# A change to a kernel

A Trainium2 kernel in raw Bass. Each change is traced through the code before it is run; then its result is given, and at the end why.

## The inputs

From the reference program:

~~~python
D_MODEL = 1024
BATCH = 1
SEQ = 256
DEPTH = 1
CTX_LEN = 256
GRID_W = 64
POOL_WINDOWS = (2, 4, 8, 16)
POOL_GROUPS = len(POOL_WINDOWS)
POOL_GROUP_DIM = 128
POOL_WIDTH = POOL_GROUPS * POOL_GROUP_DIM
GLA_HEADS = 4
GLA_DK = D_MODEL // 2
GLA_DV = D_MODEL
GLA_HK = GLA_DK // GLA_HEADS
GLA_HV = GLA_DV // GLA_HEADS
GLA_GATE_RANK = 16
GLA_GATE_NORMALIZER = 16.0
GLA_CHUNK = 64
N_BRANCHES = 2
IN_WIDTHS = (POOL_WIDTH, GLA_DK, GLA_DK, GLA_DV, GLA_DV, N_BRANCHES * D_MODEL, 2 * GLA_GATE_RANK)
IN_SPLITS = tuple(int(s) for s in np.cumsum(IN_WIDTHS)[:-1])
D_IN = int(sum(IN_WIDTHS))
N_GROUPS = 4
EXPERTS_PER_GROUP = 8
N_EXPERTS = N_GROUPS * EXPERTS_PER_GROUP
TOP_K_IN_GROUP = 2
D_EXPERT = D_MODEL // 2
MOD_CHUNKS = 6
EPS = 1e-6
DEPTH_2 = 2
CHUNK = 64
RMS_EPS = 1e-6
DN_WIDTH = D_MODEL // 2
DN_DHEAD = 128
DN_HEADS = DN_WIDTH // DN_DHEAD
DN_CONV = 4
SA_WIDTH = D_MODEL // 4
SA_DHEAD = 64
SA_HEADS = SA_WIDTH // SA_DHEAD
SA_DKV = SA_DHEAD
IDX_HEADS = 4
def setup_inputs(seed=0):
    out = dict(first_inputs(seed))
    for name, value in second_inputs(seed + 1).items():
        if name != "x":
            out[name + "_2"] = value
    return out
def setup_inputs(seed=0):
    import zlib
    import numpy as np
    out = dict(_drawn_inputs(seed))
    spreads = {}
    factors = {'router_grp_b': 8.0,
     'router_exp_b': 4.342,
     'hg_lb_2': 8.0,
     'hg_norm_2': 10.397,
     'gla_onorm_g': 2.914,
     'dn_norm_2': 5.892,
     'g_ffn_post_2': 3.044}
    for name, (base, spread) in spreads.items():
        noise = np.random.default_rng([zlib.crc32(name.encode()), seed]).standard_normal(out[name].shape)
        drawn = base * np.exp(spread * noise) if base else spread * noise
        out[name] = jnp.asarray(drawn.astype(out[name].dtype))
    for name, factor in factors.items():
        out[name] = (out[name] * factor).astype(out[name].dtype)
    return out
~~~

## The kernel

This version passes the check below. Parts that the changes do not touch are left out, as marked.

~~~python
from contextlib import ExitStack
import numpy as np
import concourse.bass as bass
from concourse import mybir
ALU = mybir.AluOpType
ACT = mybir.ActivationFunctionType
F32 = mybir.dt.float32
I32 = mybir.dt.int32
AX = mybir.AxisListType
P = 128
D = 1024
T = 256
# ... lines 13 to 45 left out
FFT = D_FF // P
FFN_CONV = 3
LAYERS = 2
# ... lines 49 to 53 left out
PER_LAYER = {
    "decay_exps": 4,
    "qkv_steps": 3, "l2_ready": 1,
    "dt_steps": 3,
    "AT_ready": 1, "B_ready": 12, "DT_arg": 1, "Gc_ready": 1, "MT_ready": 1, "Sh_ready": 1, "X0T_ready": 2,
    "conv_ready": 3, "down_first": 8, "first_copied": 8, "gated_sums": 16, "fg_ready": 1, "g_ready": 1,
    "gated": 11, "gelu_ready": 11, "gx_ready": 2, "h_ready3": 32, "hg_args": 1, "hg_exp": 4, "kdec_ready": 1,
    "kvb_ready": 6, "oa_ready": 1, "mixer_squares": 2, "oam_ready": 2, "oc_ready": 1,
# ... lines 62 to 68 stand in the diff
         "held_copied": 6 + 4 * len(SEVEN), "fourth_read": 10}
def constants():
    i = np.arange(P)
    r, c = i[:, None], i[None, :]
    same = (r // CH) == (c // CH)
    parts = {
# ... lines 75 to 78 left out
        "one": np.ones((P, 1)),
# ... lines 80 to 92 left out
    for w in (2, 4, 8, 16):
        cnt.append(1.0 / (np.minimum(g + w // 2, GRID_W) - np.maximum(g - w // 2, 0)))
# ... lines 95 to 97 left out
    for tt in range(TT):
        q = (tt * P + i)[:, None] // CH
        adm.append(np.where(t[None, :] // CH <= q, 0.0, -BIG))
# ... lines 101 to 130 left out
def build(nc, W, out):
    offs, _ = constants()
    ctx = ExitStack()
    with ctx:
# ... lines 135 to 155 left out
        xT = sb("xT", [P, KT, T])
# ... lines 157 to 170 left out
        PS = ctx.enter_context(nc.psum_tensor("PS", [P, 8, 512], F32))
# ... lines 172 to 187 left out
        psum_free = [sem(f"psum_free{b}") for b in range(8)]
        bank_uses = [0] * 8
        units_done = [0]
        def S(name):
            return sem(name)
# ... lines 193 to 195 left out
            def bank(self, pe, key):
                b = self.banks[len(self.at) % len(self.banks)]
                if bank_uses[b]:
                    pe.wait_ge(psum_free[b], bank_uses[b])
                bank_uses[b] += 1
                units_done[0] += 1
                self.at[(self.layer, key)] = (units_done[0], b, bank_uses[b])
                return b
# ... lines 204 to 210 left out
            def read(self, eng, key):
                u, b, _ = self.at[(self.layer, key)]
                eng.wait_ge(psum_full, u)
                return b
            def place(self, key):
                return self.at[(self.layer, key)][1]
            def freed(self, eng, key):
                _, b, use = self.at[(self.layer, key)]
                eng.wait_ge(psum_free[b], use)
        ph1, ph2, ph3 = Phase(range(1, 8)), Phase(range(4, 8)), Phase([4, 5, 6, 7, 0, 1, 2, 3])
        def th(t):
            return slice(t * P, (t + 1) * P)
        def due(name, n=1):
            return PER_LAYER[name] * ph3.layer + n + AHEAD.get(name, 0)
# ... lines 225 to 447 left out
        gated = A3.view[:, 4096:4096 + FFT * T].rearrange("p (f t) -> p f t", f=FFT)
# ... lines 449 to 452 left out
        part = A3.view[:, 16640:16640 + 1024].rearrange("p (n t i c) -> p n t i c", n=2, t=TT, i=2)
        pairs_at = A3.view[:, 17664:17664 + 256].rearrange("p (k c) -> p k c", k=2)
        rsb = A3.view[:, 14336:14336 + 2048]
        tsum = A3.view[:, 17920:17920 + 2048].rearrange("p (n k c) -> p n k c", n=4, k=4)
# ... lines 457 to 467 stand in the diff
                      ("three", LAST_UP), ("six", "d0"), ("seven", "d0"), ("three", "d0")]
        for s in range(1, DOWN_SUMMED):
            order += [(n, f"d{s}") for n in ("one", "two", "four", "five", "six", "seven", "three")]
        order[-7:] = [(n, f"d{DOWN_SUMMED - 1}") for n in ("one", "two", "six", "seven", "four", "five", "three")]
        product_at = {step: n + 1 for n, step in enumerate(order)}
# ... lines 473 to 480 left out
        xtok = A3.view[:, 20480:20480 + D]
# ... lines 482 to 491 left out
        for name, n in ROWS_A:
            PARAMS.append((rowsA[at:at + n, :], W[name].rearrange(
# ... lines 494 to 496 left out
        for l in range(LAYERS):
# ... lines 498 to 532 left out
        for n, after in enumerate((("u", 0), ("gate", 0), ("gate", 1), ("gate", 3))):
# ... lines 534 to 580 left out
        where3 = {(n, j): i for i, (n, j, _) in enumerate(SL3)}
# ... lines 582 to 585 left out
        last_unit3 = {}
# ... lines 587 to 593 left out
        def _(pe):
# ... lines 595 to 678 left out
            def seven_project(name, j):
                key = (name, j)
                raw, rows = lambda v, k: seven_quarter(key, v, k), lambda k, t: seven_rows(name, k, t)
                def summed(n):
                    pe.wait_ge(S("weights_summed"), seven_sums(key, n))
                    return seven_weights[key][n - 1]
                def tokens(n):
                    pe.wait_ge(S("tokens_summed"), seven_token_sums(key, n))
                    return seven_tokens[name][n - 1]
                def product(b, w4, b4, first=False, end=False):
# ... lines 689 to 692 left out
                    last.then_inc(S("sum_products"), 1)
# ... lines 694 to 699 left out
                pe.wait_ge(S("held_copied"), seven_held(key, 1))
# ... lines 701 to 704 left out
                pe.wait_ge(S("held_copied"), seven_held(key, 2))
                product(b_a, w4, b4)
                w4 = summed(4)
                pe.wait_ge(S("held_copied"), seven_held(key, 3))
                product(b_d, w4, rows(1, 1), end=True)
                b4 = tokens(4)
                pe.wait_ge(S("held_copied"), seven_held(key, 4))
# ... lines 712 to 735 left out
            def v_product(bank, tokens, weights, first=False, end=False, waits=lambda t: None, ts=range(TT)):
                for t in ts:
# ... lines 738 to 742 left out
                    last.then_inc(S("sum_products"), 1)
            def sums_made(n):
                pe.wait_ge(S("weights_summed"), n)
# ... lines 746 to 840 left out
                tiles(ph1, ("gate", h // 2, h % 2), [(slice(i * T, (i + 1) * T),
                                                      lambda k, f=2 * (h % 2) + i: w[:, k, f * P:(f + 1) * P], hx)
                                                     for i in range(2)], KT)
# ... lines 844 to 948 left out
            out_steps("three")
# ... lines 950 to 1168 left out
            def half_sums(b, n, t, count):
                for i in range(2):
                    pe.wait_ge(S("part_sums"), count + i)
                    last = mm(PS[:, b, n * P:(n + 1) * P], C("ones"), part[:, n, t, i, :], start=(i == 0), stop=(i == 1))
                last.then_inc(S("summed") if n else psum_full, 1)
            def turn(key, parts):
                b = ph3.bank(pe, key)
                for i, v in enumerate(parts):
                    last = nc.tensor.transpose(PS[:, b, i * P:(i + 1) * P], v, C("ident"))
                last.then_inc(psum_full, 1)
            for l in range(LAYERS):
# ... lines 1180 to 1241 left out
                if l == 0:
                    b = ph3.bank(pe, "x2_sums")
                    for t in range(TT):
                        for i in range(2):
                            pe.wait_ge(S("part_sums"), 2 * t + i + 1)
# ... lines 1247 to 1471 left out
                def mixers(k):
                    if k == 6 and not waited:
                        pe.wait_ge(S("oc_ready"), due("oc_ready", 1))
                        waited.append(k)
# ... lines 1476 to 1490 left out
                out_unit(1, 0, lambda: half_sums(bs, 0, 0, due("part_sums", 1)))
                out_unit(1, 1, lambda: half_sums(bs, 1, 0, due("part_sums", 3)))
                bs1 = ph3.bank(pe, ("middle_sums", 1))
                for j in range(2):
                    last_unit3[where3[("out", j)]] = ("out", 1, j)
                second = [when_ready(lambda k, t=t: (("h_ready3", due("h_ready3", (2 + t) * KT + k + 1)),),
                                     lambda k, t=t: hT[:, k, th(t)]) for t in range(TT)]
                def up_slab(j):
                    slab3("up", j)
                    return ring[:, where3[("up", j)] % 3, :].rearrange("p (v k n) -> p v k n", v=2, k=KT)
                def up_part(b, j, v, t):
                    w2 = up_slab(j)
                    for i in range(2):
                        for k in range(KT):
                            last = mm(PS[:, b, i * T + t * P:i * T + (t + 1) * P], w2[:, v, k, th(i)], second[t](k),
# ... lines 1506 to 1528 stand in the diff
                    m = j - FIRST_SUMMED
                    pe.wait_ge(S("weights_summed"), due("weights_summed", 4 * m + n))
                    return wsum[:, m % 3, n - 1, :].rearrange("p (k c) -> p k c", k=4)
                def product(b, w4, b4, first=False, end=False):
                    for i in range(2):
                        for k in range(4):
                            last = mm(PS[:, b, th(i)], w4[:, k, th(i)], b4[:, k, :], start=(first and i == 0 and k == 0),
                                      stop=(end and i == 1 and k == 3), skip_group_check=True)
                    last.then_inc(S("sum_products"), 1)
                def one_and_two(j):
                    b = ph3.hold(pe, ("A", j))
# ... lines 1540 to 1545 stand in the diff
                def five_and_six(j):
                    b = ph3.hold(pe, ("D", j))
                    w4 = summed(j, 1)
                    if j == FIRST_SUMMED:
                        pe.wait_ge(S("tokens_summed"), due("tokens_summed", 4))
                    product(b, w4, tsum[:, 0], first=True)
                    w4 = summed(j, 2)
                    pe.wait_ge(S("held_copied"), held_due(j, 1))
                    product(ph3.place(("A", j)), w4, tsum[:, 1])
                def four(j):
                    pe.wait_ge(S("fourth_read"), due("fourth_read", j - FIRST_SUMMED + 1))
                    product(ph3.place(("A", j)), raw(j, 1, 1), tsum[:, 3], end=True)
                def three(j):
# ... lines 1559 to 1565 stand in the diff
                    if j > FIRST_SUMMED:
                        four(j - 1)
                        three(j - 1)
                def down_quarter(s, v, k):
                    return slab3("down", s, 4, D)[:, 2 * k:2 * k + 2, 512 * v:512 * (v + 1)]
                def down_summed(s, n):
                    m = LAST_UP - FIRST_SUMMED + 1 + s
                    pe.wait_ge(S("weights_summed"), due("weights_summed", 4 * m + n))
                    return wsum[:, m % 3, n - 1, :].rearrange("p (k c) -> p k c", k=2)
                def down_tokens(s, n):
                    pe.wait_ge(S("gated_sums"), due("gated_sums", 4 * s + n))
                    return tokens_at[s][:, n - 1]
                def down_product(name, s):
                    if s == 0:
                        ph3.hold(pe, ("down", name))
                    if name in ("one", "two"):
                        pe.wait_ge(S("gated"), due("gated", 2 * s + 2))
                        k = ("one", "two").index(name)
                        w4, b4 = down_quarter(s, 0, k), gated[:, 4 * s + 2 * k:4 * s + 2 * k + 2, th(0)]
                    elif name == "four":
                        w4, b4 = down_quarter(s, 1, 1), down_tokens(s, 4)
                    elif name == "three":
                        w4, b4 = down_summed(s, 4), gated[:, 4 * s + 2:4 * s + 4, th(1)]
                    else:
                        n = ("five", "six", "seven").index(name) + 1
# ... lines 1591 to 1596 left out
                    last.then_inc(S("sum_products"), 1)
                for name, s in order[[n for n, _ in enumerate(order) if order[n] == ("one", "d0")][0]:]:
                    if s == LAST_UP:
                        {"seven": seven, "four": four, "three": three}[name](s)
# ... lines 1601 to 1603 left out
                pe.wait_ge(S("gated"), due("gated", FFT // 2))
# ... lines 1605 to 1612 left out
                def out_turned(t, g, b):
                    pe.wait_ge(S("x_new"), due("x_new", 5 + 2 * t + g))
# ... lines 1615 to 1651 left out
        def _(sp):
            early = offs["one"][0] + 1
            sp.dma_start(cst[:, 0:early], W["consts"][:, 0:early]).then_inc(consts_in, 16)
# ... lines 1655 to 1675 left out
            for i, (name, j, src) in enumerate(SL1[1:], 1):
                if i < 3:
                    sp.wait_ge(S("mod_read"), 2 * i)
                else:
                    if i == 3:
                        sp.dma_start(cst[:, early:], W["consts"][:, early:]).then_inc(consts_in, 16)
# ... lines 1682 to 1688 left out
                    if SL1[i - 3][0] == "v":
                        sp.wait_ge(S("sum_products"), 14 if SL1[i - 3][1] else 4)
                        sp.wait_ge(S("weights_summed"), 4)
                    elif SL1[i - 3][0:2] in SEVEN:
                        sp.wait_ge(S("sum_products"), seven_products(SL1[i - 3][0:2], 7))
                        sp.wait_ge(S("weights_summed"), seven_sums(SL1[i - 3][0:2], 4))
# ... lines 1695 to 1723 left out
            sp.wait_ge(S("sum_products"), seven_products(("gbr", 1), 7))
            fetch(3, *first[3])
            for i in range(len(SL1) - 3, len(SL1)):
                if SL1[i][0] == "wo":
                    sp.wait_ge(S("sum_products"), out_product("four", SL1[i][1]))
                    sp.wait_ge(S("weights_summed"), out_sums(SL1[i][1], 4))
                else:
                    sp.wait_ge(S("weights_summed"), seven_sums(SL1[i][0:2], 4))
# ... lines 1732 to 1823 left out
            for l in range(LAYERS):
                ph3.layer = l
                for i, (name, j, parts) in enumerate(SL3):
# ... lines 1827 to 1830 left out
                    if l or i >= 3:
# ... lines 1832 to 1835 left out
                        elif SL3[before][0] == "up":
                            n = SL3[before][1] - FIRST_SUMMED + 1
                            sp.wait_ge(S("sum_products"), products_due("four", SL3[before][1]))
                            sp.wait_ge(S("weights_summed"), due("weights_summed", 4 * n))
                        elif SL3[before][1] < DOWN_SUMMED:
                            sp.wait_ge(S("sum_products"), products_due("four", f"d{SL3[before][1]}"))
                            sp.wait_ge(S("weights_summed"),
# ... lines 1843 to 1862 left out
        def _(act):
# ... lines 1864 to 1966 left out
            for g in range(2):
                b = ph1.read(act, ("u", 0, g))
                A(hboth[:, 2 * g:2 * g + 2, 0:T], PS[:, b, :].rearrange("p (h t) -> p h t", h=2),
                  ACT.Copy).then_inc(psum_free[b], 1)
            for d in range(2):
                for hp in range(2):
                    b = ph1.read(act, ("s0", d, hp))
                    A(s0[:, d, 2 * hp:2 * hp + 2, :], PS[:, b, :].rearrange("p (h v) -> p h v", h=2),
                      ACT.Copy).then_inc(psum_free[b], 1)
# ... lines 1976 to 1989 left out
            def seven_copies(key):
                n = SEVEN.index(key)
                for m, (bank, product, dst) in enumerate((("A", 1, seven_place(key, 0, 0)), ("A", 3, seven_place(key, 0, 1)),
# ... lines 1993 to 1995 left out
                    act.wait_ge(S("sum_products"), seven_products(key, product))
                    A(dst, pair_of_tiles(ph1.place((bank, key))), ACT.Copy).then_inc(S("held_copied"), 1)
            for j in (2, 3):
# ... lines 1999 to 2004 left out
                act.wait_ge(S("sum_products"), seven_products(unit, 7))
# ... lines 2006 to 2012 left out
            def squares_of_x1(t):
                for j in range(2):
                    act.wait_ge(S("x1_new"), 2 * t + j + 1)
                    A(h2n[:, 4 * j:4 * j + 4, th(t)], xT[:, 4 * j:4 * j + 4, th(t)], ACT.Square).then_inc(S("sq2"), 1)
# ... lines 2017 to 2022 left out
            def by_token_out(t, g):
                b = ph2.read(act, ("h2t", t, g))
                A(h2t[:, t, :].rearrange("p (k q) -> p q k", k=KT)[:, g * 64:(g + 1) * 64, :],
                  PS[:, b, :].rearrange("p (q k) -> p q k", k=KT), ACT.Copy).then_inc(psum_free[b], 1)
# ... lines 2027 to 2041 left out
            def gathered_low(i):
                act.wait_ge(S("gathered"), act.snap(i * 2 - 1))
                A(hg[:, 0:4, :], PS[:, 6, :].rearrange("p (k s) -> p k s", k=4), ACT.Copy).then_inc(S("hg_lo"), 1)
            def visit(i, m):
# ... lines 2046 to 2049 left out
                A(hid.rearrange("p f s -> p (f s)"), PS[:, 4, :], ACT.Copy).then_inc(S("hid_ready"), 1)
                act.wait_ge(S("y_half"), i)
                A(ytok[:, 0:512], PS[:, 6, :], ACT.Copy).then_inc(S("y_lo"), 1)
            def small_visit(i, m, h, more=True):
# ... lines 2054 to 2059 left out
                A(hid_few.rearrange("p f s -> p (f s)"), PS[:, 4, 0:256], ACT.Copy).then_inc(S("hid_ready"), 1)
                act.wait_ge(S("y_half"), i)
                A(ytok[rows, 0:512], PS[rows, 6, :], ACT.Copy).then_inc(S("y_lo"), 1)
# ... lines 2063 to 2074 left out
            for t in range(TT):
                for i in range(2):
                    act.wait_ge(S("x2_new"), 2 * t + i + 1)
                    A(sc3[:, 4 * i:4 * i + 4, th(t)], xT[:, 4 * i:4 * i + 4, th(t)], ACT.Square).then_inc(S("sq3"), 1)
# ... lines 2079 to 2086 left out
            for l in range(LAYERS):
# ... lines 2088 to 2108 left out
                A(kbb[high, :], PS[low, b, 0:T], ACT.Copy).then_inc(psum_free[b], 1)
# ... lines 2110 to 2113 left out
                A(vtk, by_token[:, :, 0:SAD], ACT.Copy).then_inc(psum_free[b], 1)
# ... lines 2115 to 2128 left out
                A(eRc, eRc, ACT.Ln, bias=C("one")).then_inc(S("dt_steps"), 1)
# ... lines 2130 to 2138 left out
                for q_ in range(2):
                    act.wait_ge(S("conv_ready"), due("conv_ready", q_ + 1))
                    four = slice(4 * q_, 4 * q_ + 4)
                    link(A(cs[:, four, :], cs[:, four, :], ACT.Silu))
                    A(sc3[:, four, :], cs[:, four, :], ACT.Square).then_inc(S("qkv_steps"), 1)
# ... lines 2144 to 2158 left out
                A(cit, PS[:, b, :].rearrange("p (t n) -> p t n", t=TT), ACT.Copy).then_inc(psum_free[b], 1)
                z4 = lambda v, g: v[:, 2 * g:2 * g + 2].rearrange("p h t c -> p (h t c)")
                for lv in range(1, 6):
                    for g in range(2):
                        b = ph3.read(act, ("Z", lv, g))
                        A(z4(Z, g), PS[:, b, 0:4 * CH], ACT.Copy).then_inc(psum_free[b], 1)
                    if lv == 3:
                        for i in range(SAH):
                            b = ph3.read(act, ("pt", i))
                            A(pT[:, i], v2(PS[:, b, :]), ACT.Copy).then_inc(psum_free[b], 1)
                    if lv == 4:
                        evac("ob", cat[:, 4:6, :])
                for t in range(TT):
                    b = ph3.read(act, ("u0", t))
                    A(u[:, t].rearrange("p h c -> p (h c)"), PS[:, b, :], ACT.Copy).then_inc(psum_free[b], 1)
# ... lines 2174 to 2188 left out
                A(kdt, PS[:, b, :].rearrange("p (t n) -> p t n", t=TT), ACT.Copy).then_inc(psum_free[b], 1)
# ... lines 2190 to 2207 left out
                def squares_of_x(n, t):
                    for i in range(2):
                        act.wait_ge(S("x_new"), due("x_new", n + i))
                        A(sc3[:, 4 * i:4 * i + 4, th(t)], xT[:, 4 * i:4 * i + 4, th(t)], ACT.Square)\
# ... lines 2212 to 2231 left out
                squares_of(("out", 1, 1), 1, slice(4, 8))
                half_root("middle_sums", 0, 1)
                squares_of_x(3, 1)
                half_root("middle_sums", 1, 1, 2)
                nc.scalar.preload_act_table_set("gelu_apprx_tanh_and_others")
                def gelu(j):
                    A(gcv[:, j % 2, 0:2, :], gcv[:, j % 2, 0:2, :], ACT.Gelu_apprx_tanh).then_inc(S("gelu_ready"), 1)
                if l + 1 == LAYERS:
                    for g in range(2):
# ... lines 2241 to 2249 stand in the diff
                                scale=ffn_tap(FFN_CONV - 1, FFT * v + 2 * m + i))
                    ins.then_inc(S("tapped"), 1)
                for j in range(FIRST_SUMMED, FFT // 2 + 2):
                    m = j - 2
                    if m >= FIRST_SUMMED:
                        ph3.freed(act, ("D", m))
                        first_taps(m, 0)
                    def hold(n, step, at):
                        act.wait_ge(S("sum_products"), products_due(step, j))
# ... lines 2259 to 2264 stand in the diff
                    if j < FFT // 2:
                        hold(1, "five", "D")
                        hold(2, "six", "A")
                    if FIRST_SUMMED < j <= FFT // 2:
                        act.wait_ge(S("sum_products"), products_due("four", j - 1))
                        b = ph3.place(("A", j - 1))
# ... lines 2271 to 2277 stand in the diff
                act.wait_ge(S("sum_products"), products_due("one", f"d{DOWN_SUMMED - 1}"))
                b = ph3.place(("down", "one"))
                A(first_part, PS[:, b, :], ACT.Copy).then_inc(psum_free[b], 1)
                for g in range(4):
                    squares_of_down(g, 0)
                half_root("end_sums", 0, 0, 0, l + 1 == LAYERS)
                if l + 1 < LAYERS:
                    squares_of_x(5, 0)
                    half_root("end_sums", 1, 0, 3)
                for g in range(4):
                    if g == 3 and l + 1 == LAYERS:
                        b = ph3.read(act, ("xo", 0, 1))
                        A(outt[:, 0, 512:1024], PS[:, b, :], ACT.Copy).then_inc(psum_free[b], 1)
# ... lines 2291 to 2293 left out
                if l + 1 < LAYERS:
# ... lines 2295 to 2301 left out
        def _(dve):
# ... lines 2303 to 2372 left out
            def v_weight_sum(n, a, b, op):
                if n % 2:
                    dve.wait_ge(S("weights_summed"), n)
                V.tensor_tensor(v_weights[n], a, b, op).then_inc(S("weights_summed"), 1)
            for h in range(GH):
# ... lines 2378 to 2387 left out
                elif h == 2:
                    v_weight_sum(2, v_quarter(1, 1), v_quarter(0, 1), ALU.subtract)
                    dve.wait_ge(S("weights_summed"), 2)
                    v_weight_sum(3, v_quarter(1, 0), v_weights[1], ALU.subtract)
            def v_token_sum(n, a, b, op):
                V.tensor_tensor(v_tokens[n], a, b, op).then_inc(S("tokens_summed"), 1)
            def v_added(bank, at, held, tile, j, frees, ts=range(TT)):
                for t in ts:
                    dve.wait_ge(S("held_copied"), held + t)
                    dve.wait_ge(S("sum_products"), at + t)
# ... lines 2398 to 2400 left out
                    ins.then_inc(psum_free[b] if frees else S("fourth_read"), 1)
            v_token_sum(0, h_quarter(1, 0), h_quarter(1, 1), ALU.add)
            dve.wait_ge(S("tokens_summed"), 1)
# ... lines 2404 to 2408 left out
            dve.wait_ge(S("sum_products"), 6)
            dve.wait_ge(S("tokens_summed"), 2)
# ... lines 2411 to 2492 left out
            def seven_weight_sums(key, ns):
                i, to = where1[key], seven_weights[key]
                (a11, a12), (a21, a22) = [[seven_quarter(key, v, k) for k in range(2)] for v in range(2)]
                for n in ns:
                    if n == 1:
                        dve.wait_ge(wl[i % 3], before1[i % 3] + 16 * (i // 3 + 1))
                    elif n % 2 == 0:
                        dve.wait_ge(S("weights_summed"), seven_sums(key, n - 1))
                    a, b_, op = ((a21, a22, ALU.add), (to[0], a11, ALU.subtract), (a11, a21, ALU.subtract),
                                 (a12, to[1], ALU.subtract))[n - 1]
                    V.tensor_tensor(to[n - 1], a, b_, op).then_inc(S("weights_summed"), 1)
            def seven_tokens_summed(key, ns):
                name, to = key[0], seven_tokens[key[0]]
                for n in ns:
                    if n % 2 == 0:
                        dve.wait_ge(S("tokens_summed"), seven_token_sums(key, n - 1))
                    a, b_ = ((seven_rows(name, 0, 1), seven_rows(name, 0, 0)), (seven_rows(name, 1, 1), to[0]),
                             (seven_rows(name, 1, 1), seven_rows(name, 0, 1)), (seven_rows(name, 1, 0), to[1]))[n - 1]
                    V.tensor_tensor(to[n - 1], a, b_, ALU.subtract).then_inc(S("tokens_summed"), 1)
            def seven_added(key):
                for bank, v, t, held, product in (("B", 0, 0, 1, 2), (None, 1, 1, 4, 0), ("D", 0, 1, 2, 6)):
                    place = seven_place(key, v, t)
                    dve.wait_ge(S("held_copied"), seven_held(key, held))
                    if bank:
                        dve.wait_ge(S("sum_products"), seven_products(key, product))
# ... lines 2518 to 2626 left out
                    V.tensor_tensor(to[n - 1], a, b_, op).then_inc(S("weights_summed"), 1)
# ... lines 2628 to 2632 left out
                V.tensor_tensor(out_tokens[n - 1], a, b_, ALU.subtract).then_inc(S("tokens_summed"), 1)
# ... lines 2634 to 2827 left out
            def four(i0, m, following):
# ... lines 2829 to 2876 left out
            for l in range(LAYERS):
# ... lines 2878 to 3157 left out
                def add_normed(n, name, t, src, frees):
                    dve.wait_ge(S("rs_ready"), due("rs_ready", n))
                    for i in range(2):
# ... lines 3161 to 3167 left out
                        V.tensor_tensor(xT[:, 4 * i:4 * i + 4, th(t)], xT[:, 4 * i:4 * i + 4, th(t)],
                                        fT[:, 4 * i:4 * i + 4, th(t)], ALU.add).then_inc(S("x_new"), 1)
                if l == 0:
                    dve.wait_ge(S("x3_ready"), 1)
                def part_sums(n, t, name, counts, src):
                    for i in range(2):
                        dve.wait_ge(S(name), due(name, counts[i]))
                        V.tensor_reduce(part[:, n, t, i, :], src[:, 4 * i:4 * i + 4, th(t)].rearrange("p k c -> p c k"),
                                        AX.X, ALU.add).then_inc(S("part_sums"), 1)
                for t in range(TT):
                    part_sums(0, t, "sq_f", (2 * t + 1, 2 * t + 2), fsq)
                    add_normed(2 * t + 1, "g_mix_post_2", t, lambda k: PS[:, ph3.place(("out", t, k // 4)), th(k % 4)],
                               lambda k: ("out", t, k // 4) if k % 4 == 3 else None)
                    part_sums(1, t, "sq_x2", (2 * t + 1, 2 * t + 2), sc3)
                    dve.wait_ge(S("x_new"), due("x_new", 2 * t + 2))
                    dve.wait_ge(S("rs_ready"), due("rs_ready", 2 * t + 2))
                    norm("g_ffn_pre_2", t, l)
                def gate(j):
                    dve.wait_ge(S("gelu_ready"), due("gelu_ready", j + 1))
                    V.tensor_tensor(gated[:, 2 * j:2 * j + 2, :], gcv[:, j % 2, 0:2, :], gcv[:, j % 2, 2:4, :], ALU.mult)\
                        .then_inc(S("gated"), 1)
                def up_conv(j, v, srcs):
                    return conv([gcv[:, j % 2, 2 * v + i, :] for i in range(2)], srcs,
                                [[ffn_tap(q_, FFT * v + 2 * j + i) for q_ in range(FFN_CONV)] for i in range(2)])[-1]
                def weight_sum(j, n):
                    m = j - FIRST_SUMMED
                    i = where3[("up", j)] if j <= LAST_UP else where3[("down", j - LAST_UP - 1)]
                    if j <= LAST_UP:
                        quarter = ring[:, i % 3, :].rearrange("p (v k q) -> p v k q", v=2, k=2)
                        (a11, a12), (a21, a22) = [[quarter[:, v, k, :] for k in range(2)] for v in range(2)]
                        to = [wsum[:, m % 3, q_, :] for q_ in range(4)]
                    else:
                        quarter = slot(i, 4).rearrange("p (k a) (v c) -> p v k a c", k=2, v=2)
                        (a11, a12), (a21, a22) = [[quarter[:, v, k] for k in range(2)] for v in range(2)]
                        to = [wsum[:, m % 3, q_, :].rearrange("p (a c) -> p a c", a=2) for q_ in range(4)]
                    if n == 1:
                        dve.wait_ge(ll[i % 3], total3[i % 3] * l + loads3[i])
                        if m >= 3:
                            before = j - 3 if j - 3 <= LAST_UP else f"d{j - 4 - LAST_UP}"
                            dve.wait_ge(S("sum_products"), products_due("three", before))
                    elif n % 2 == 0:
                        dve.wait_ge(S("weights_summed"), due("weights_summed", 4 * m + n - 1))
# ... lines 3210 to 3226 stand in the diff
                def later_taps(m, v):
                    dsts, srcs = [[w[:, m % 2, 2 * v + i, :] for i in range(2)] for w in (gcv, upc)]
                    for d in range(1, FFN_CONV):
                        for dst, src, w in zip(dsts, srcs, taps_of(m, v)):
                            ins = V.scalar_tensor_tensor(dst[:, d:], src[:, 0:T - d], w[FFN_CONV - 1 - d], dst[:, d:],
# ... lines 3232 to 3235 left out
                for j in range(FIRST_SUMMED, FFT // 2 + 2):
                    m = j - 2
                    if m >= FIRST_SUMMED:
                        dve.wait_ge(S("held_copied"), held_due(m, 3))
                        dve.wait_ge(S("sum_products"), products_due("three", m))
                        b = ph3.place(("D", m))
                        V.tensor_tensor(upc[:, m % 2, 0:2, th(1)], held[:, 2, m % 2], two(b), ALU.add).then_inc(psum_free[b], 1)
                        dve.wait_ge(S("tapped"), due("tapped", 2 * (m - FIRST_SUMMED) + 1))
                        link(later_taps(m, 1))
                        dve.wait_ge(S("tapped"), due("tapped", 2 * (m - FIRST_SUMMED) + 2))
                        later_taps(m, 0).then_inc(S("value_conv"), 1)
                    if j < FFT // 2:
                        weight_sum(j, 3)
                        if m >= FIRST_SUMMED:
                            dve.wait_ge(S("value_conv"), due("value_conv", m - FIRST_SUMMED + 1))
                        dve.wait_ge(S("held_copied"), held_due(j, 1))
                        dve.wait_ge(S("sum_products"), products_due("two", j))
# ... lines 3253 to 3258 stand in the diff
                        V.tensor_tensor(upc[:, (j - 1) % 2, 2:4, th(1)], held[:, 1, (j - 1) % 2],
                                        two(ph3.place(("A", j - 1))), ALU.add).then_inc(S("fourth_read"), 1)
                    if m >= FIRST_SUMMED:
                        gate(m)
                    if j < FFT // 2:
                        weight_sum(j, 4)
                    if j < LAST_UP:
                        weight_sum(j + 1, 1)
                        weight_sum(j + 1, 2)
                    elif j <= LAST_UP + 1:
                        for n in range(1, 5):
                            weight_sum(j + 1, n)
                for s in range(2, DOWN_SUMMED):
                    for n in range(1, 5):
                        weight_sum(LAST_UP + 1 + s, n)
                per = 2 if l + 1 < LAYERS else 1
                part_of = lambda v, t: down_part_of[:, t, 4 * v:4 * v + 4, :]
                four_tiles = lambda w: w.rearrange("p (k c) -> p k c", k=4)
                def gathered(out, other, name, frees=True):
                    dve.wait_ge(S("sum_products"), products_due(name, f"d{DOWN_SUMMED - 1}"))
# ... lines 3279 to 3284 left out
                dve.wait_ge(S("gated"), due("gated", LAST_UP + 1))
                ph3.freed(dve, ("down", "one"))
                gathered(part_of(0, 0), four_tiles(first_part), "two")
                gathered(four_tiles(U2), four_tiles(first_part), "six")
                ph3.freed(dve, ("down", "six"))
                gathered(four_tiles(U3), four_tiles(U2), "seven")
                ph3.freed(dve, ("down", "seven"))
                gathered(part_of(1, 0), four_tiles(U3), "four")
                gathered(four_tiles(U4), four_tiles(U2), "five", False)
                gathered(part_of(1, 1), four_tiles(U3), "five")
                gathered(part_of(0, 1), four_tiles(U4), "three")
# ... lines 3296 to 3311 left out
                for t in range(TT if l + 1 < LAYERS else 1):
                    end_of_layer(t)
                    if l + 1 < LAYERS:
                        part_sums(1, t, "sq_x2", (2 * t + 5, 2 * t + 6), sc3)
                        dve.wait_ge(S("x_new"), due("x_new", 2 * t + 6))
# ... lines 3317 to 3337 left out
            for g in range(2):
                dve.wait_ge(S("f_turned"), g + 1)
                V.scalar_tensor_tensor(outt[:, 1, 512 * g:512 * (g + 1)], PS[:, ph3.place(("ft", g)), :], rcol,
                                       xtok[:, 512 * g:512 * (g + 1)], ALU.mult, ALU.add).then_inc(S("out_copied"), 1)
        @block.gpsimd
        def _(pool):
# ... lines 3344 to 3375 left out
            for t in range(TT):
                for i in range(2):
# ... lines 3378 to 3381 left out
                    pool.sem_inc(S("part_sums"), 1)
            for l in range(LAYERS):
# ... lines 3384 to 3409 left out
                def sum_tokens():
                    pool.wait_ge(S("h_ready3"), due("h_ready3", 4 * KT))
                    b11, b12, b21, b22 = [hT[:, 4 * k:4 * k + 4, th(t)] for k in range(2) for t in range(2)]
                    nc.gpsimd.tensor_tensor(tsum[:, 0], b12, b11, ALU.subtract).then_inc(S("tokens_summed"), 1)
                    pool.wait_ge(S("tokens_summed"), due("tokens_summed", 1))
                    nc.gpsimd.tensor_tensor(tsum[:, 1], b22, tsum[:, 0], ALU.subtract).then_inc(S("tokens_summed"), 1)
                    nc.gpsimd.tensor_tensor(tsum[:, 2], b22, b12, ALU.subtract).then_inc(S("tokens_summed"), 1)
                    pool.wait_ge(S("tokens_summed"), due("tokens_summed", 2))
                    nc.gpsimd.tensor_tensor(tsum[:, 3], b21, tsum[:, 1], ALU.subtract).then_inc(S("tokens_summed"), 1)
# ... lines 3419 to 3430 left out
                for s in range(DOWN_SUMMED):
                    pool.wait_ge(S("gated"), due("gated", 2 * s + 2))
                    if s in (1, 2):
                        pool.wait_ge(S("sum_products"), products_due("four", LAST_UP))
                    elif s == 3:
                        pool.wait_ge(S("sum_products"), products_due("three", LAST_UP))
# ... lines 3437 to 3460 left out
~~~

## The check

Each version is built for the chip and then run in the instruction-level simulator with its race detector on. The run must end, and the outputs must be finite and agree with the reference within bounds. A version can fail by a data race, a semaphore race, a deadlock, NaN or inf, wrong values, a read of memory that it has not written, or a refusal by the build. The simulator fills memory that was never written with NaN and refuses most reads of bytes that still belong to an earlier tile.

## Change 1, to the kernel above

~~~diff
--- before.py
+++ after.py
@@ -62,7 +62,7 @@
     "p_arg": 2, "p_exp": 2, "part_sums": 16, "p_ready": 2, "qdec2_ready": 1, "qdec_ready": 1, "qk_levels": 4,
     "qk_normed": 2, "relu_used": 4, "rs_ready": 8, "sq_f": 12, "sq_x2": 8, "summed": 4,
     "x_new": 8, "zt_ready": 1,
-    "weights_summed": 52, "tapped": 18, "tokens_summed": 4, "sum_products": 91, "held_copied": 27, "fourth_read": 9, "value_conv": 9,
+    "weights_summed": 56, "tapped": 20, "tokens_summed": 4, "sum_products": 98, "held_copied": 30, "fourth_read": 10, "value_conv": 10,
 }
 SEVEN = (("gate", 2), ("gate", 3), ("gbr", 0), ("gbr", 1))
 AHEAD = {"part_sums": 2 * TT, "sum_products": 28 + 7 * len(SEVEN), "weights_summed": 12 + 4 * len(SEVEN), "tokens_summed": 16,
@@ -457,11 +457,14 @@
         held = A3.view[:, 14336:14336 + 1536].rearrange("p (n b i c) -> p n b i c", n=3, b=2, i=2)
         upc = cat.rearrange("p k t -> p (k t)").rearrange("p (b j t) -> p b j t", b=2, j=4)
         wsum = ringflat[:, 3 * SLAB:].rearrange("p (b n q) -> p b n q", b=3, n=4)
-        FIRST_SUMMED = 2
+        FIRST_SUMMED = 1
         LAST_UP = FFT // 2 - 1
-        order = [(n, FIRST_SUMMED) for n in ("one", "two", "five", "six")]
+        EARLY = (FIRST_SUMMED, FIRST_SUMMED + 1)
+        order = [(n, j) for j in EARLY for n in ("one", "two")] + [("five", FIRST_SUMMED), ("six", FIRST_SUMMED)]
         for j in range(FIRST_SUMMED + 1, LAST_UP + 1):
-            order += [("one", j), ("two", j), ("seven", j - 1), ("five", j), ("six", j), ("four", j - 1), ("three", j - 1)]
+            if j not in EARLY:
+                order += [("one", j), ("two", j)]
+            order += [("seven", j - 1), ("five", j), ("six", j), ("four", j - 1), ("three", j - 1)]
         order += [(n, LAST_UP) for n in ("seven", "four", "three")]
         DOWN_SUMMED = 4
         order[-3:] = [("one", "d0"), ("two", "d0"), ("seven", LAST_UP), ("four", "d0"), ("five", "d0"), ("four", LAST_UP),
@@ -1506,23 +1509,6 @@
                                       start=(k == 0), stop=(k == KT - 1))
                     if t:
                         last.then_inc(psum_full, 1)
-                early = []
-                for j in range(2):
-                    for v in range(2):
-                        early.append((ph3.bank(pe, ("up", j, v)), j, v))
-                        up_part(*early[-1], 0)
-                        if (j, v) == (0, 0):
-                            half_sums(bs1, 0, 1, due("part_sums", 5))
-                        elif (j, v) == (1, 0):
-                            half_sums(bs1, 1, 1, due("part_sums", 7))
-                for b, j, v in early:
-                    up_part(b, j, v, 1)
-                if l + 1 == LAYERS:
-                    pe.wait_ge(S("x_new"), due("x_new", 4))
-                    for g in range(2):
-                        turn(("xt", g), [xT[:, 4 * g + k, th(1)] for k in range(4)])
-                for j in range(FIRST_SUMMED):
-                    last_unit3[where3[("up", j)]] = ("up", j, 1)
                 def raw(j, v, k):
                     return up_slab(j)[:, v, 4 * k:4 * k + 4, :]
                 def summed(j, n):
@@ -1540,6 +1526,23 @@
                     product(b, raw(j, 0, 0), hT[:, 0:4, th(0)], first=True)
                     b = ph3.hold(pe, ("B", j))
                     product(b, raw(j, 0, 1), hT[:, 4:8, th(0)], first=True, end=True)
+                first_up = []
+                for v in range(2):
+                    first_up.append(ph3.bank(pe, ("up", 0, v)))
+                    up_part(first_up[v], 0, v, 0)
+                    if v == 0:
+                        half_sums(bs1, 0, 1, due("part_sums", 5))
+                for j in EARLY:
+                    one_and_two(j)
+                    if j == FIRST_SUMMED:
+                        half_sums(bs1, 1, 1, due("part_sums", 7))
+                for v in range(2):
+                    up_part(first_up[v], 0, v, 1)
+                last_unit3[where3[("up", 0)]] = ("up", 0, 1)
+                if l + 1 == LAYERS:
+                    pe.wait_ge(S("x_new"), due("x_new", 4))
+                    for g in range(2):
+                        turn(("xt", g), [xT[:, 4 * g + k, th(1)] for k in range(4)])
                 def seven(j):
                     pe.wait_ge(S("held_copied"), held_due(j, 3))
                     product(ph3.place(("A", j)), summed(j, 3), tsum[:, 2])
@@ -1559,7 +1562,8 @@
                     pe.wait_ge(S("held_copied"), held_due(j, 2))
                     product(ph3.place(("D", j)), summed(j, 4), hT[:, 4:8, th(1)], end=True)
                 for j in range(FIRST_SUMMED, FFT // 2):
-                    one_and_two(j)
+                    if j not in EARLY:
+                        one_and_two(j)
                     if j > FIRST_SUMMED:
                         seven(j - 1)
                     five_and_six(j)
@@ -2241,9 +2245,6 @@
                         b = ph3.read(act, ("xt", g))
                         A(xtok[:, 512 * g:512 * (g + 1)], PS[:, b, :], ACT.Copy).then_inc(psum_free[b], 1)
                 two = lambda b: PS[:, b, 0:T].rearrange("p (i c) -> p i c", i=2)
-                for j in range(FIRST_SUMMED):
-                    ph3.freed(act, ("up", j, 0))
-                    gelu(j)
                 def first_taps(m, v):
                     for i in range(2):
                         ins = A(gcv[:, m % 2, 2 * v + i, :], upc[:, m % 2, 2 * v + i, :], ACT.Copy,
@@ -2259,6 +2260,9 @@
                         A(held[:, n, j % 2], two(ph3.place((at, j))), ACT.Copy).then_inc(S("held_copied"), 1)
                     if j < FFT // 2:
                         hold(0, "one", "A")
+                    if j == FIRST_SUMMED:
+                        ph3.freed(act, ("up", 0, 0))
+                        gelu(0)
                     if m >= FIRST_SUMMED:
                         act.wait_ge(S("value_conv"), due("value_conv", m - FIRST_SUMMED + 1))
                         gelu(m)
@@ -2271,7 +2275,8 @@
                         A(upc[:, (j - 1) % 2, 2:4, th(0)], two(b), ACT.Copy).then_inc(psum_free[b], 1)
                         ph3.freed(act, ("A", j - 1))
                         act.wait_ge(S("fourth_read"), due("fourth_read", j - FIRST_SUMMED))
-                        act.wait_ge(S("gated"), due("gated", j - 2))
+                        if j > 2:
+                            act.wait_ge(S("gated"), due("gated", j - 2))
                         first_taps(j - 1, 1)
                 log_exp_table()
                 act.wait_ge(S("gated"), due("gated", LAST_UP + 1))
@@ -3210,17 +3215,12 @@
                     a, b_, op = ((a21, a22, ALU.add), (to[0], a11, ALU.subtract), (a11, a21, ALU.subtract),
                                  (a12, to[1], ALU.subtract))[n - 1]
                     V.tensor_tensor(to[n - 1], a, b_, op).then_inc(S("weights_summed"), 1)
-                for j in range(FIRST_SUMMED):
-                    if j:
-                        weight_sum(FIRST_SUMMED, 1)
-                        weight_sum(FIRST_SUMMED, 2)
-                    for v in range(2):
-                        b = ph3.read(dve, ("up", j, v))
-                        up_conv(j, v, [PS[:, b, i * T:(i + 1) * T] for i in range(2)]).then_inc(psum_free[b], 1)
-                        ph3.freed(dve, ("up", j, v))
-                    if j:
-                        gate(j - 1)
-                gate(FIRST_SUMMED - 1)
+                weight_sum(FIRST_SUMMED, 1)
+                weight_sum(FIRST_SUMMED, 2)
+                for v in range(2):
+                    b = ph3.read(dve, ("up", 0, v))
+                    up_conv(0, v, [PS[:, b, i * T:(i + 1) * T] for i in range(2)]).then_inc(psum_free[b], 1)
+                    ph3.freed(dve, ("up", 0, v))
                 two = lambda b: PS[:, b, 0:T].rearrange("p (i c) -> p i c", i=2)
                 def taps_of(j, v):
                     return [[ffn_tap(q_, FFT * v + 2 * j + i) for q_ in range(FFN_CONV)] for i in range(2)]
@@ -3253,6 +3253,8 @@
                         b = ph3.place(("B", j))
                         V.tensor_tensor(upc[:, j % 2, 0:2, th(0)], held[:, 0, j % 2], two(b), ALU.add)\
                             .then_inc(psum_free[b], 1)
+                    if j == FIRST_SUMMED:
+                        gate(0)
                     if FIRST_SUMMED < j <= FFT // 2:
                         dve.wait_ge(S("held_copied"), held_due(j - 1, 2))
                         dve.wait_ge(S("sum_products"), products_due("seven", j - 1))
~~~

### Trace

1. The hunks, in order.
- PER_LAYER: weights_summed 56, tapped 20, sum_products 98, held_copied 30, fourth_read 10, value_conv 10.
- `FIRST_SUMMED = 1`, `EARLY = (1, 2)`; `order` begins one1, two1, one2, two2, five1, six1.
- PE: the `early` block, the xt turns and `last_unit3` are removed.
- PE: new block with up 0 only, `one_and_two` for 1 and 2 between its halves, then the xt turns.
- PE: the main loop skips `one_and_two` for EARLY.
- ACT: the gelu prologue is removed; `gelu(0)` moves inside trip j=1 after `hold(0, "one", "A")`.
- ACT: the `gated` wait is guarded by `j > 2`.
- DVE: the prologue keeps only up 0; `gate(0)` moves into trip j=1.

2. Counts. `"gated": 11` gives FFT//2 = 11, LAST_UP = 10, ten summed slabs j=1..10. Products: 7·10 + 7·4 = 98. Weight sums: 4·(10+4) = 56. Held 3·10 = 30, tapped 2·10 = 20, fourth_read and value_conv 10. `h_ready3` waits and the eight `part_sums` waits stay. All constants agree.

3. Does `order` match PE issue? PE issues one1, two1, one2, two2, then five1, six1 (j=1), then seven1, five2, six2, four1, three1 (j=2), then one3, two3, seven2. That is the list. `product_at`: one1=1, two1=2, one2=3, two2=4, five1=5, six1=6, seven1=7, five2=8, six2=9, four1=10, three1=11. `held_due` is left out; the ACT order hold0, hold1, hold2 per j is unchanged.

4. Banks. `b = self.banks[len(self.at) % len(self.banks)]` rotates over eight banks; `hold` is left out and is taken to allocate like `bank`, as its frees `psum_free[b]` suggest. With bs1 at position 0: up00=1, up01=2, A1=3, B1=4, A2=5, B2=6.
Layer 0: D1=7, D2=8 (bs1's bank), A3=9 (up00), B3=10 (up01), D3=11 (A1, freed by ACT trip 2 after four1), A4=12 (B1), B4=13 (A2), D4=14 (B2), A5=15 (D1). Each earlier owner is finished by products issued before the new claim, so no cycle arises.
Layer 1: xt0=7, xt1=8 (bs1, freed after `half_sums(bs1, 1, 1, ...)`, issued earlier), D1=9 (up00, freed by DVE's `up_conv`), D2=10, A3=11 (A1, four1 is issued in trip 2), B3=12 (B1), D3=13 (A2's bank).

5. Position 13 in layer 1 needs care. D3 is claimed in `five_and_six(3)`, and `bank` does `pe.wait_ge(psum_free[b], bank_uses[b])`. The bank holding A2 is freed only by ACT:
`act.wait_ge(S("sum_products"), products_due("four", j - 1))` then `A(upc[:, (j - 1) % 2, 2:4, th(0)], two(b), ACT.Copy).then_inc(psum_free[b], 1)`, for j=3. PE trip 3 runs `one_and_two(3)`, `seven(2)`, `five_and_six(3)`, and only afterwards `four(2)`. So PE would block on the freeing of A2 before issuing four2, which that freeing needs.

6. Recount of that distance. Claims after A2 in layer 1: B2 (+1), xt0 (+2), xt1 (+3), D1 (+4), D2 (+5), A3 (+6), B3 (+7), D3 (+8). Under plain rotation D3 lands on A2's bank, whatever the starting offset. In layer 0 the two turns are absent: D3 is +6, and +8 is B4, claimed in trip 4 after four2. In the passing code the steady order A, B, D puts A(j)+8 at D(j+2), two trips later, so the passing version says nothing on whether `hold` avoids held banks.

7. Is plain rotation what `hold` does? Lines 204 to 210 are left out. `one_and_two` calls `ph3.hold(pe, key)` with the arguments of `bank`, and `freed` reads `_, b, use = self.at[...]`, so `hold` enters the same `at` table, whose length picks the bank. The down stage holds seven banks at once (`if s == 0: ph3.hold(pe, ("down", name))`) with `order[-3:]` arranged by hand: one, two, seven10, four, five, four10, three10, six, seven, three. Test against rotation: A10=0, B10=1, D10=2, down one=3, two=4, four=5, five=6, six=7, seven=8 (A10, after four10), three=9 (B10). Positions 5 and 6 fall on A9.. check: A9=−3≡5, B9≡6, D9≡7, all finished by trip 10. The hand order keeps the claim on A10's bank after four10, which is just what plain rotation demands. The printed lines show no skipping of held banks.

8. The remaining places. `tsum` and `part`, `held`, `upc`: `held[:, 0, 1]` is written by ACT after `products_due("one", 1)`. Earlier than before? `held` aliases `rsb` at 14336. ACT's first hold formerly followed `ph3.freed(act, ("up", j, 0))`, which ordered it after DVE's `norm` and `up_conv`. Now `hold(0, "one", "A")` comes first and waits only for product 1, which depends on tile 0's `hT`. ACT has by then run `half_root("middle_sums", 1, 1, 2)`, and DVE's `norm("g_ffn_pre_2", 1, l)` may still be reading its result. `held[:, 0, 1]` covers columns 14592 to 14848 in view elements (strides 512, 256); which columns norm reads for t=1 is left out. An overlap cannot be shown, so this remains a possible race only.

9. `one_and_two` reads `hT[:, 0:8, th(0)]` after `up_part(..., 0)`, whose `second[0]` waits cover all eight k; slab loads are awaited by `slab3` in `up_slab`. Slab up 2 needs a ring slot held by an out slab or earlier, released through `last_unit3` set before; up 0's slot is released after its t=1 parts. Up 3 is first needed in trip 3. Ordered.

10. A1 stays open while up_part t=1 and A2 run in other banks; each `first=True` start clears only its own bank, as the Trainium skill page "PSUM — Partial Sum Buffer" states, so the group survives.

11. gcv slots. `first_taps(1, 1)` at j=2 writes `gcv[:, 1]`, with no earlier use as a `gcv` slot in the layer; at j=3 `first_taps(2, 1)` writes slot 0 after `gated` reaches 1, which is `gate(0)`. `gate(0)` waits `gelu_ready` 1 from ACT trip 1, which waits only for DVE's prologue. `gelu(0)` and `gate(0)` keep their counts at 11. No cycle here.

12. Weighing. The bank cycle of steps 5 to 7 holds on every schedule in layer 1: PE waits at D3 for A2's release, ACT waits for four2, which PE has not issued. It rests on `hold` rotating as `bank` does, which the down order supports. The `held`/`rsb` overlap would come earlier, in layer 0, but cannot be established from the printed lines. The forecast is a deadlock in the last layer at `five_and_six(3)`.

Verdict before the run: it deadlocks (chance of passing: 14 in 100).

### Result

The version deadlocked.

~~~text
DeadlockException: Deadlock detected!
simulate(): machine quiescent with 13 timeline(s) still parked — deadlock:
  Core 0: PE waits for ACT, ACT waits for PE.
  The program has branches, so an instruction said to be still to come may never run.
  Core 0: PE is stuck at I-6293 (EventSemaphore, just before kernel.py:1521): psum_free4 (Sem131) is 53 and must be >= 54. ACT I-9101 (Activation, kernel.py:2275) would add 1, but comes 2 instructions after I-9097, where ACT is stuck; 5 more instructions would add to it.
  Core 0: ACT is stuck at I-9097 (Activation, kernel.py:2260): sum_products (Sem142) is 168 and must be >= 169. PE I-6301 (Matmult, kernel.py:1521) would add 1, but comes 8 instru
~~~

## Trying a fix

Step 5 found it: psum_free4, 53 against 54, is PE's claim for D3; kernel.py:2275 is ACT's release of A2; sum_products 169 is 154 + 15, five3, 168 being seven2. The repair takes the two xt claims out of the eight from A2 to D3.

~~~diff
--- before.py
+++ after.py
@@ -1175,6 +1175,7 @@
                     last = mm(PS[:, b, n * P:(n + 1) * P], C("ones"), part[:, n, t, i, :], start=(i == 0), stop=(i == 1))
                 last.then_inc(S("summed") if n else psum_full, 1)
-            def turn(key, parts):
-                b = ph3.bank(pe, key)
+            def turn(key, parts, b=None):
+                if b is None:
+                    b = ph3.bank(pe, key)
                 for i, v in enumerate(parts):
                     last = nc.tensor.transpose(PS[:, b, i * P:(i + 1) * P], v, C("ident"))
@@ -1533,4 +1534,5 @@
                     if v == 0:
                         half_sums(bs1, 0, 1, due("part_sums", 5))
+                xt_banks = [ph3.bank(pe, ("xt", g)) for g in range(2)] if l + 1 == LAYERS else []
                 for j in EARLY:
                     one_and_two(j)
@@ -1543,5 +1545,5 @@
                     pe.wait_ge(S("x_new"), due("x_new", 4))
                     for g in range(2):
-                        turn(("xt", g), [xT[:, 4 * g + k, th(1)] for k in range(4)])
+                        turn(("xt", g), [xT[:, 4 * g + k, th(1)] for k in range(4)], xt_banks[g])
                 def seven(j):
                     pe.wait_ge(S("held_copied"), held_due(j, 3))
~~~

From A1 on, the last layer now has layer 0's spacing: D3 takes A1's bank, and B4 takes A2's after four2. The turns stay behind the second halves of up 0, so psum_full still rises in unit order. B1 and B2 now likely wait for out and bs1 banks, whose releases need only products already issued. The end of the last layer is untested and could hide another fault, which is a smaller risk. Chance of passing: 84 in 100.

The patched version passed the check.

The run confirms that the claims suffice where they now stand; the patched version was not run on a chip. The patch cures the fault and keeps the early products. It gives up only late claiming: the two banks lie reserved while slabs 1 and 2 multiply. The claims could also stand between `one_and_two(1)` and `one_and_two(2)`, as A1 then sees seven claims before four1; this rests on the count alone and was not run. The forecast's guess at `out` and `bs1` banks rests on left-out claims and was not tested alone.

## Why change 1 failed

`bank` picks `self.banks[len(self.at) % len(self.banks)]` over eight banks and waits for the last owner's release. A claim must therefore not fall eight claims after a unit whose release needs later PE work. The rule comes from the code of `bank`. The lines of `hold` are left out, but the message shows its claim for D3 waiting for the release of A2. Before the change the turns preceded every A, B and D unit of the layer. A chip would hang too, since the semaphore waits cannot be met.

The trace in hindsight. Steps 5 and 6 decided it. Step 12 is false in placing ACT at the four2 wait; the message parks it earlier in trip 3, at the wait for five3, in the same cycle. Step 6's "A(j)+8 at D(j+2)" holds: D(j), D(j+1) and D(j+2) are +2, +5 and +8. Step 9's "Up 3 is first needed in trip 3" is true of PE only: DVE's `weight_sum(j + 1, 1)` reads that slab in trip 2. Step 11's "waits only for DVE's prologue" omits that `hold(0, "one", "A")` first waits for product one1. Neither slip bears on the cycle. Steps 4 and 7 rested on the left-out `hold`; the message settles that it does not skip A2's bank. Step 8's possible `held`/`rsb` race rested on left-out lines; the patched version keeps the order of ACT's copies and the detector raised nothing.

To carry over. When PSUM banks are handed out in rotation and a change moves a claim or adds one, count for each long-held unit the claims up to the one that reuses its bank, separately for layers with extra conditional claims. Check that all PE work which the release waits for, also through earlier waits of the releasing engine, is issued before that claim.
